# A change to a kernel

A Trainium2 kernel in raw Bass. Each change is traced through the code before it is run; then its result is given, and at the end why.

## The inputs

From the reference program:

~~~python
D_MODEL = 1024
BATCH = 1
SEQ = 1024
DEPTH = 1
ATT_HEADS = 8
ATT_HEAD_DIM = 64
ATT_WIDTH = ATT_HEADS * ATT_HEAD_DIM
Q_BLOCK = 128
CONV_WIDTH = 512
CONV_TAPS = 31
SC_WIDTH = 512
SC_TAPS = 3
N_BRANCH = 3
_IN_SIZES = (ATT_WIDTH, ATT_WIDTH, ATT_WIDTH, ATT_HEADS,
             CONV_WIDTH, CONV_WIDTH, SC_WIDTH, SC_WIDTH, SC_WIDTH)
IN_COLS = sum(_IN_SIZES)
IN_SPLITS = [sum(_IN_SIZES[:i + 1]) for i in range(len(_IN_SIZES) - 1)]
N_EXPERTS = 32
N_GROUPS = 8
EXPERTS_PER_GROUP = N_EXPERTS // N_GROUPS
TOP_K = 2
EXPERT_FF = 512
DISPATCH_BLOCK = 256
DEEPNORM_ALPHA = (2 * DEPTH) ** 0.25
DEEPNORM_BETA = (8 * DEPTH) ** -0.25
LN_EPS = 1e-5
kernel_name = "fox_conformer_shortconv_grouped_moe_deepnorm"
_drawn_inputs = setup_inputs
def setup_inputs(seed: int = 0) -> dict:
    key = jax.random.key(seed)
    ks = jax.random.split(key, 24)
    f32 = jnp.float32
    L, D = DEPTH, D_MODEL
    nrm = lambda k, shape: jax.random.normal(k, shape, f32)
    x = nrm(ks[0], (BATCH, SEQ, D))
    w_in = nrm(ks[1], (L, D, IN_COLS)) * D ** -0.5
    b_forget = 3.0 + 0.1 * nrm(ks[2], (L, ATT_HEADS))
    conv_w = nrm(ks[3], (L, CONV_TAPS, CONV_WIDTH)) * CONV_TAPS ** -0.5
    conv_b = 0.02 * nrm(ks[4], (L, CONV_WIDTH))
    conv_ln_g = 1.0 + 0.02 * nrm(ks[5], (L, CONV_WIDTH))
    conv_ln_b = 0.02 * nrm(ks[6], (L, CONV_WIDTH))
    sc_w = nrm(ks[7], (L, SC_TAPS, SC_WIDTH)) * SC_TAPS ** -0.5
    w_branch = nrm(ks[8], (L, N_BRANCH, ATT_WIDTH, D)) * (ATT_WIDTH ** -0.5 * DEEPNORM_BETA)
    w_gate = nrm(ks[9], (L, N_BRANCH, D, D)) * D ** -0.5
    b_gate = 0.02 * nrm(ks[10], (L, N_BRANCH, D))
    w_out = nrm(ks[11], (L, D, D)) * (D ** -0.5 * DEEPNORM_BETA)
    ln1_g = 1.0 + 0.02 * nrm(ks[12], (L, D))
    ln1_b = 0.02 * nrm(ks[13], (L, D))
    w_up = nrm(ks[14], (L, N_EXPERTS, D, 2 * EXPERT_FF)) * D ** -0.5
    w_down = nrm(ks[15], (L, N_EXPERTS, EXPERT_FF, D)) * (EXPERT_FF ** -0.5 * DEEPNORM_BETA)
    ln2_g = 1.0 + 0.02 * nrm(ks[16], (L, D))
    ln2_b = 0.02 * nrm(ks[17], (L, D))
    w_router = nrm(ks[18], (D, N_EXPERTS)) * D ** -0.5
    b_router = 0.01 * nrm(ks[19], (N_EXPERTS,))
    return {"x": x, "w_in": w_in, "b_forget": b_forget, "conv_w": conv_w,
            "conv_b": conv_b, "conv_ln_g": conv_ln_g, "conv_ln_b": conv_ln_b,
            "sc_w": sc_w, "w_branch": w_branch, "w_gate": w_gate, "b_gate": b_gate,
            "w_out": w_out, "ln1_g": ln1_g, "ln1_b": ln1_b, "w_up": w_up,
            "w_down": w_down, "ln2_g": ln2_g, "ln2_b": ln2_b,
            "w_router": w_router, "b_router": b_router}
def setup_inputs(seed=0):
    import zlib
    import numpy as np
    out = dict(_drawn_inputs(seed))
    spreads = {}
    factors = {'b_forget': 34.808,
     'conv_b': 3.859,
     'conv_ln_g': 4.329,
     'conv_ln_b': 7.729,
     'b_gate': 5.446,
     'ln2_g': 8.203,
     'ln2_b': 8.23}
    for name, (base, spread) in spreads.items():
        noise = np.random.default_rng([zlib.crc32(name.encode()), seed]).standard_normal(out[name].shape)
        drawn = base * np.exp(spread * noise) if base else spread * noise
        out[name] = __import__('jax').numpy.asarray(drawn.astype(out[name].dtype))
    for name, factor in factors.items():
        out[name] = (out[name] * factor).astype(out[name].dtype)
    return out
~~~

## The kernel

This version passes the check below. Parts that the changes do not touch are left out, as marked.

~~~python
import numpy as np
import concourse.bass as bass
from concourse import mybir
from contextlib import ExitStack
FP32 = mybir.dt.float32
FP32R = mybir.dt.float32r
BF16 = mybir.dt.bfloat16
I32 = mybir.dt.int32
ALU = mybir.AluOpType
ACT = mybir.ActivationFunctionType
AX = mybir.AxisListType
P = 128
# ... lines 13 to 17 left out
HEADS, DH = 8, 64
W = 512
CT = W // P
# ... lines 21 to 26 left out
RING = 4
# ... lines 28 to 56 left out
PAIRS = []
for _r in range(CT):
    PAIRS += [("h", "c", _r), ("b", "q", _r)] + ([("a", "g", _r + 1)] if _r + 1 < CT else []) + [("k", "v", _r)]
NP = len(PAIRS)
UNITS = 7
FIRST = 4
LO_DVE = ()
COL = dict(g=G0, a=A0, c=C0, h=H0, b=B0, q=Q0, k=K0, v=V0)
CB = FIRST + NP * UNITS
GT = 2 * KT
CC = CB + 2 * GT
# ... lines 68 to 78 left out
POST = [1 + sum(POSTS[_p[0]] for _p in PAIRS[:_s + 1]) for _s in range(NP)]
TAPS_AFTER = dict(h=(0, 0, 2, 1, 2, 1, 1), b=(0, 2, 2, 1, 2, 1, 1), a=(1, 2, 1, 1, 2, 1, 1), k=(1, 2, 2, 1, 2, 1, 1))
TAPS = [(0, 1, 2, 1, 1, 0, 0), (0, 0, 1, 1, 2, 1, 1)] + [TAPS_AFTER[PAIRS[_s - 1][0]] for _s in range(2, NP)]
# ... lines 82 to 85 left out
ACT_OUT = [1 + sum(_p[1] in "gq" for _p in PAIRS[:_s + 1]) for _s in range(NP)]
def program(nc, x, w_in, b_forget, conv_w, conv_b, conv_ln_g, conv_ln_b, sc_w,
# ... lines 88 to 95 left out
    with ctx:
# ... lines 97 to 119 left out
        w_raw = at("w_raw", [P, RING, KC, P], FP32, 144)
        w_hi = at("w_hi", [P, RING, KC, P], FP32R, 152)
        w_lo = at("w_lo", [P, RING, KC, P], FP32R, 160)
# ... lines 123 to 262 left out
        raw_in = [sem(f"raw_in{i}") for i in range(RING)]
        hi_ok = sem("hi_ok")
        lo_ok = sem("lo_ok")
        w_used = sem("w_used")
        lo_pool, w_sum, p1_ok, c_add, act_out, post = (sem(n) for n in ("lo_pool", "w_sum", "p1_ok", "c_add", "act_out", "post"))
        conv_chain = sem("conv_chain")
        sc_out, conv_out, conv_in, sc_in = sem("sc_out"), sem("conv_out"), sem("conv_in"), sem("sc_in")
        qkv_out = sem("qkv_out")
        qk_in, v_in, aug_in = sem("qk_in"), sem("v_in"), [sem("aug_in0"), sem("aug_in1")]
        qk_h, qk_l = sem("qk_h"), sem("qk_l")
# ... lines 273 to 333 left out
        def chunk(s, j):
            return FIRST + s * UNITS + j
# ... lines 336 to 339 left out
        def by_pool(c):
            return FIRST <= c < CB and (c - FIRST) % UNITS not in LO_DVE
        def wait_lo(e, c):
            if by_pool(c):
                e.wait_ge(lo_pool, sum(by_pool(i) for i in range(c + 1)))
            else:
                e.wait_ge(lo_ok, sum(not by_pool(i) for i in range(min(c + 1, CB))) + max(c + 1 - CB, 0))
        def whole(c):
            if c < FIRST:
                return w_raw[:, c]
            if c >= CB:
                return w_raw[:, c % RING]
            s, j = (c - FIRST) // UNITS, (c - FIRST) % UNITS
            return (w_raw[:, 0], w_s1[:], w_s2[:], w_raw[:, 2], w_raw[:, 1], w_s1[:], w_raw[:, 3] if s % 2 == 0 else w_far[:])[j]
        def raw_loads(c):
            return 1 if c < FIRST else 1 + NP + (c - CB) // RING + 1
# ... lines 356 to 360 left out
        def _(sp):
            def load_x(t):
                sp.dma_start(x_raw[:, t, :], x[0, t * P:(t + 1) * P, :]).then_inc(tile_in[t], 16)
            def raw(c):
                if c < FIRST:
                    half = c % 2
                    src = w_in[0, half * KC * P:(half + 1) * KC * P, (G0, A0)[c // 2]:(G0, A0)[c // 2] + P]
                elif c < CC:
                    m, half = (c - CB) // 2, (c - CB) % 2
                    src = w_gate[0, 1 + m // KT, half * KC * P:(half + 1) * KC * P, m % KT * P:(m % KT + 1) * P]
                else:
                    kind, j, half = STREAM[c - CC]
                    if kind == "g":
                        src = w_gate[0, 0, half * KC * P:(half + 1) * KC * P, j * P:(j + 1) * P]
                    else:
                        src = w_branch[0, j // KT, :, j % KT * P:(j % KT + 1) * P]
                if c >= CB + RING:
                    wait_lo(sp, c - RING)
                elif c >= CB:
                    wait_lo(sp, chunk(NP - 1, (0, 4, 3, 6)[c % RING]))
                    sp.wait_ge(w_sum, SUMS0 + 4 * NP)
                sp.dma_start(w_raw[:, c % RING], src.rearrange("(k p) n -> p k n", p=P)).then_inc(raw_in[c % RING], 16)
            def load_pair(s):
                one, two, i = PAIRS[s]
                def block(dst, kind, half, done):
                    col = COL[kind] + i * P
                    sp.dma_start(dst, w_in[0, half * KC * P:(half + 1) * KC * P, col:col + P].rearrange("(k p) n -> p k n", p=P)).then_inc(done, 16)
                if s:
                    wait_lo(sp, chunk(s - 1, 0))
                    sp.wait_ge(w_sum, SUMS0 + 4 * s - 1)
                else:
                    wait_lo(sp, 0)
                block(w_raw[:, 0], one, 0, raw_in[0])
                if s > 1:
                    wait_lo(sp, chunk(s - 2, 6))
                elif s == 0:
                    wait_lo(sp, 3)
                block(whole(chunk(s, 6)), two, 1, raw_in[3])
                if s:
                    wait_lo(sp, chunk(s - 1, 3))
                    sp.wait_ge(w_sum, SUMS0 + 4 * s)
                else:
                    wait_lo(sp, 2)
                block(w_raw[:, 2], one, 1, raw_in[2])
                if s:
                    wait_lo(sp, chunk(s - 1, 4))
                else:
                    wait_lo(sp, 1)
                block(w_raw[:, 1], two, 0, raw_in[1])
            def store_pair(s):
                one, two, i = PAIRS[s]
                if one == "b":
                    sp.wait_ge(act_out, ACT_OUT[s])
                    sp.dma_start(qkv_d[0, i * P:(i + 1) * P, :], qs[0][:]).then_inc(qkv_out, 16)
                    sp.wait_ge(post, POST[s])
                    sp.dma_start(sc_d[i * P:(i + 1) * P, :], sc1[:]).then_inc(sc_out, 16)
                elif one == "k":
                    sp.wait_ge(c_add, added(s, "c12"))
                    sp.dma_start(qkv_d[1, i * P:(i + 1) * P, :], qs[1][:]).then_inc(qkv_out, 16)
                    sp.wait_ge(c_add, added(s, "c21"))
                    sp.dma_start(qkv_d[2, i * P:(i + 1) * P, :], qs[0][:]).then_inc(qkv_out, 16)
            def store_conv(i):
                sp.wait_ge(conv_chain, (i + 1) * CTAPS)
                sp.dma_start(conv_d[i * P:(i + 1) * P, :], cst[:]).then_inc(conv_out, 16)
            def store_forget():
                sp.wait_ge(f_dve, 6)
                for side, row, src in ((0, 0, f_hi), (0, 1, f_lo), (0, 2, fc), (0, 3, fc),
                                       (1, 0, fe), (1, 1, fe), (1, 2, f_hi), (1, 3, f_lo)):
                    sp.dma_start(forget_d[:, side, row, :], src[:].bitcast(FP32)).then_inc(forget_out, 16)
            def load_qk(h):
                i, u = h // 2, h % 2
                if h >= 1:
                    sp.wait_ge(qk_l, 2 * h)
                    sp.wait_ge(qk_h, 3 * h)
                for s, dst in ((0, q_raw), (1, k_raw)):
                    for half in range(2):
                        sp.dma_start(dst[half * DH:(half + 1) * DH, :], qkv_d[s, i * P + u * DH:i * P + (u + 1) * DH, :]).then_inc(qk_in, 16)
            def load_v(i):
                if i >= 1:
                    sp.wait_ge(v_t, 2 * i)
                if i == CT - 1:
                    sp.wait_ge(qkv_out, 16 * 3 * CT)
                sp.dma_start(vt_raw[:], qkv_d[2, i * P:(i + 1) * P, :]).then_inc(v_in, 16)
            for t in range(4):
                load_x(t)
            raw(0)
            raw(1)
            for t in range(4, TT):
                load_x(t)
            raw(2)
            raw(3)
            for lo, hi, src in ((ROW_CONVW, ROW_SCW, conv_w[0]), (ROW_SCW, ROW_CONVB, sc_w[0]), (ROW_CONVB, ROW_LNG, conv_b),
                                (ROW_LNG, ROW_LNB, conv_ln_g), (ROW_LNB, ROW_BGATE, conv_ln_b),
                                (ROW_BGATE, ROWS, b_gate[0].rearrange("n (h w) -> (n h) w", w=W))):
                sp.dma_start(rows[lo:hi, :], src).then_inc(rows_in, 16)
            sp.dma_start(wf_raw[:], w_in[0, :, F0:A0].rearrange("(k p) n -> p k n", p=P),
                         allow_slow_non_contiguous=True).then_inc(wf_in, 16)
# ... lines 458 to 478 stand in the diff
            for n in range(STEPS):
                m, q = n // 4, n % 4
                if n % TT == 6 and n // TT + 2 < HEADS:
                    load_qk(n // TT + 2)
                if n % (2 * TT) == 4 and n // (2 * TT) + 1 < HEADS // 2:
                    load_v(n // (2 * TT) + 1)
                if q < 2:
                    raw(CB + 2 * (m + 2) + q)
            def load_wo(k):
                if k >= 3:
                    sp.wait_ge(wo_l, k - 2)
                sp.dma_start(wo_raw[:, k % 3, :], w_out[0, k * P:(k + 1) * P, :]).then_inc(wo_in[k % 3], 16)
            def load_gate(t):
                sp.wait_ge(merge_ok, t - 1)
                sp.dma_start(gate_s[t % 2][:], gates_d[t - KT]).then_inc(gate_in[t % 2], 16)
            for c in range(CC + 4, CE + 6):
                if c < CE:
                    raw(c)
                if c == CC + 6:
                    sp.wait_ge(o_ok, 4 * HEADS)
                    sp.wait_ge(conv_out, 16 * CT)
                    sp.dma_start(conv[:], conv_d.rearrange("(j p) n -> p j n", p=P)).then_inc(conv_in, 16)
                if c == CC + 9:
                    sp.wait_ge(br_l, CT)
                    for k in range(3):
                        load_wo(k)
                t = c - 5 - POS["b", KT, 0] + KT
                if KT <= t < NBR * KT:
                    load_gate(t)
                if t == KT + 1:
                    sp.dma_start(sc_raw[:], sc_d.rearrange("(j p) n -> p j n", p=P)).then_inc(sc_in, 16)
                if KT + 3 <= t < 2 * KT:
                    load_wo(t - KT)
            sp.wait_ge(wo_l, KT)
            sp.dma_start(w_rt[:], w_router.rearrange("(k p) n -> p k n", p=P)).then_inc(par6_in, 16)
            sp.dma_start(b_rt[:], b_router).then_inc(par6_in, 16)
            sp.wait_ge(w_used, POS["b", 2 * KT - 1, 0] + 1 + RING)
            sp.dma_start(lng1[:], ln1_g[0].partition_broadcast(P)).then_inc(par6_in, 16)
            sp.dma_start(lnb1[:], ln1_b[0].partition_broadcast(P)).then_inc(par6_in, 16)
            def fetch(k):
                b, i = (0, k) if k < UPT // 2 else ((k + 2) // 6, (k + 2) % 6)
                if k >= RRAW:
                    sp.wait_ge(e_all, 2 * (k - RRAW + 1))
                if i < UPT // 2:
                    src = w_up[0, b, 2 * i * P:2 * (i + 1) * P, :]
                else:
                    src = w_down[0, b - 1, (2 * i - UPT) * P:(2 * i + 2 - UPT) * P, :]
                sp.dma_start(e_raw[k % RRAW][:], src.rearrange("(k p) n -> p k n", p=P)).then_inc(eraw_in[k % RRAW], 16)
            for t in range(2):
                sp.dma_start(x_res[t][:], x[0, t * P:(t + 1) * P, :]).then_inc(xres_in[t], 16)
            sp.wait_ge(merge_ok, NBR * KT)
            for dst, src in ((gcol, ln1_g), (bcol, ln1_b)):
                sp.dma_start(dst[:], src[0].rearrange("(k p) -> p k", p=P), allow_slow_non_contiguous=True).then_inc(par6_in, 16)
            for t in range(TT):
                if t + 2 < TT:
                    sp.wait_ge(y1_ok, t + 1)
# ... lines 535 to 590 left out
        def _(pool):
# ... lines 592 to 615 left out
            def w_sums(s, m):
                if m == 1:
                    pool.wait_ge(raw_in[1], 16 * (s + 2))
                    pool.wait_ge(raw_in[3], 16 * (s + 2))
                    if s:
                        wait_lo(pool, chunk(s - 1, 5))
                    ins = nc.gpsimd.tensor_tensor(w_s1[:], w_raw[:, 1], whole(chunk(s, 6)), ALU.add)
                elif m == 2:
                    pool.wait_ge(raw_in[0], 16 * (s + 2))
                    pool.wait_ge(w_sum, SUMS0 + 4 * s + 1)
                    if s:
                        wait_lo(pool, chunk(s - 1, 2))
                    ins = nc.gpsimd.tensor_tensor(w_s2[:], w_s1[:], w_raw[:, 0], ALU.subtract)
                elif m == 3:
                    ins = nc.gpsimd.tensor_tensor(w_raw[:, 1], w_raw[:, 0], w_raw[:, 1], ALU.subtract)
                else:
                    pool.wait_ge(raw_in[2], 16 * (s + 2))
                    wait_lo(pool, chunk(s, 1))
                    ins = nc.gpsimd.tensor_tensor(w_s1[:], w_raw[:, 2], w_s2[:], ALU.subtract)
                ins.then_inc(w_sum, 1)
            def split_w(c):
                if by_pool(c):
                    pool.wait_ge(hi_ok, c + 1)
                    nc.gpsimd.tensor_tensor(w_lo[:, c % RING], whole(c), w_hi[:, c % RING], ALU.subtract).then_inc(lo_pool, 1)
            def split_qk(h):
                u = h % 2
                pool.wait_ge(qk_h, 3 * h + 2)
                nc.gpsimd.tensor_tensor(k_two[u][DH:P, :], k_raw[DH:P, :], k_two[u][DH:P, :], ALU.subtract).then_inc(qk_l, 1)
                nc.gpsimd.tensor_tensor(q_low[u][0:DH, :], q_raw[0:DH, :], q_dup[u][0:DH, :], ALU.subtract).then_inc(qk_l, 1)
            def load_aug(h):
                if h >= 2:
                    pool.wait_ge(s_ok, TT * (h - 1))
                for s, dst in ((0, q_low[h % 2]), (1, k_aug[h % 2])):
                    pool.dma_start(dst[DH:AUG, :], forget_d[h, s]).then_inc(aug_in[h % 2], 16)
            def store_gate(m):
                pool.wait_ge(tanh_ok, 2 * m + 4)
                pool.dma_start(gates_d[m], gate_t[m % 2][:]).then_inc(gate_out[m % 2], 16)
            for t in range(4):
                whole_x(t)
            for u in range(4):
                x_sums(u)
            for m in (1, 2, 3):
                w_sums(0, m)
            for c in range(FIRST, FIRST + 3):
                split_w(c)
            pool.wait_ge(xt_l, TT + 16)
            nc.gpsimd.memset(upad[0][:, 0:CTAPS - 1], 0.0).then_inc(consts, 1)
            nc.gpsimd.memset(hpad[:, 0:STAPS - 1], 0.0).then_inc(consts, 1)
            for s in range(NP):
                for j in range(UNITS):
                    if chunk(s, j + 3) < CB:
                        split_w(chunk(s, j + 3))
                    if j == 0:
                        w_sums(s, 4)
                    if 3 <= j <= 5 and s + 1 < NP:
                        w_sums(s + 1, j - 2)
# ... lines 672 to 677 stand in the diff
            def clear_p(n, done):
                r = ORDER[n % TT]
                for i, p in enumerate((pt_hi, pt_lo)):
                    if done + i:
                        pool.wait_ge(p_zero, done + i)
                    nc.gpsimd.memset(p[n % 2][:, r + 1, 0:P].bitcast(FP32), 0.0).then_inc(p_zero, 1)
            pool.wait_ge(w_used, RING + CB)
            pool.wait_ge(post, POST[-1])
            pool.wait_ge(c_add, added(NP - 1, "c21"))
            pool.wait_ge(qk_l, 2)
            for i, n in enumerate((2, 5, 1)):
                clear_p(n, 2 * i)
            for n in range(STEPS):
                if n % TT == 2 and n > TT:
                    pool.wait_ge(o_ok, attended(n - 3) + 1)
                    pool.wait_ge(qk_l, 2 * (n // TT + 1))
                    clear_p(n - 1, 4 + 4 * (n // TT))
                if n % TT == 5:
                    pool.wait_ge(o_ok, attended(n - 3) + 1)
                    pool.wait_ge(qk_l, 2 * min(n // TT + 2, HEADS))
                    clear_p(n + 1, 6 + 4 * (n // TT))
                if n % TT == 0 and 2 <= n // TT + 1 < HEADS:
                    load_aug(n // TT + 1)
                if n % 4 == 1 and n >= 4:
                    store_gate(n // 4 - 1)
                if n % TT == 3 and n // TT + 1 < HEADS:
                    pool.wait_ge(p_zero, 6 + 4 * (n // TT))
                    split_qk(n // TT + 1)
            store_gate(GT - 1)
            pool.wait_ge(wo_l, KT)
            def steps(dst, pattern, base, channel_multiplier):
                nc.gpsimd.iota(dst, pattern, base=base, channel_multiplier=channel_multiplier,
                               allow_small_or_imprecise_dtypes=True).then_inc(r_const, 1)
            pool.wait_ge(merge_ok, NBR * KT)
            steps(gneg[:], [[-1, NG]], NG, 0)
            steps(lij[:], [[0, GRP], [1, EPG], [-1, EPG]], 0, 0)
            steps(biota[:], [[1, NOV]], NE, 0)
            steps(iota_p[:], [[1, P]], 0, 0)
            steps(tokm[:], [[P, TT]], -NO_TOK, 1)
            steps(expert_i[:], [[1, NBLK]], 0, 0)
            nc.gpsimd.memset(one_b[:], 1.0).then_inc(r_const, 1)
            nc.gpsimd.memset(ones_e[:], 1.0).then_inc(r_const, 1)
            nc.gpsimd.memset(one_f[:], 1.0).then_inc(r_const, 1)
            nc.gpsimd.memset(prev_b[:, 0, :], 0.0).then_inc(r_const, 1)
            pool.wait_ge(r_const, 10)
            nc.gpsimd.affine_select(out=tri_b[:], in_=one_b[:], compare_op=ALU.is_ge, fill=0.0,
                                    base=-1, pattern=[[1, P]], channel_multiplier=-1).then_inc(r_const, 1)
            def store_z(t):
                pool.dma_start(z_d[bass.ds(t * P, P), 0:D], x1_scaled[:]).then_inc(z_init, 16)
                pool.dma_start(z_d[bass.ds(t * P, P), D:D + 1], x1_sum[:, bass.ds(t, 1)], allow_slow_non_contiguous=True).then_inc(z_init, 16)
            with nc.gpsimd.Fori(0, TT - 1) as t:
                pool.wait_ge(x1s_ok, t + 1)
                pool.sem_inc(passed, 1)
                store_z(t)
            pool.wait_ge(y_mm, TT)
            nc.gpsimd.memset(xg[:], 0.0).then_inc(xg_zero, 1)
# ... lines 734 to 787 left out
        def _(pe):
# ... lines 789 to 797 left out
            pe.sem_inc(w_used, RING)
# ... lines 799 to 811 left out
            def in_mm(c, cut):
                half = c % 2
                return product(lambda h, n: ps[:, 2 * (c // 2) + h, :],
                               [(lambda k, w=w: w[:, c % RING, k - half * KC, :], lambda k, a, b, v=v: v[:, k, a:b])
                                for w, v in ((w_hi, xt_hi), (w_hi, xt_lo), (w_lo, xt_hi))],
                               range(half * KC, (half + 1) * KC), cut, half == 0, (0, 1) if half else ())
            def pair_mm(s, j):
                c, bank = chunk(s, j), bank_of(s, j)
                for k in range(KC):
                    for n, (w, p) in enumerate(PARTS):
# ... lines 822 to 825 left out
                        last = nc.tensor.matmul(ps[:, bank, :], w[:, c % RING, k, :], mv, start=k == 0 and n == 0,
                                                stop=k == KC - 1 and n == PASSES - 1)
                last.then_inc(w_used, 1)
# ... lines 829 to 853 left out
            for c in range(FIRST):
                in_mm(c, HALVES[1:]).then_inc(w_used, 1)
# ... lines 856 to 869 left out
            for s in range(NP):
                for j in range(UNITS):
# ... lines 872 to 887 left out
                    wait_lo(pe, chunk(s, j))
                    pair_mm(s, j)
            def scores(n):
# ... lines 891 to 898 left out
                elif n == 0:
                    pe.wait_ge(c_add, added(NP - 1, "c12"))
                else:
                    pe.wait_ge(c_add, added(NP - 1, "c21"))
# ... lines 903 to 938 left out
            def gate_half(n):
                m, h, j = n // 4, n % 4 // 2, n % 2
                c = CB + 2 * m + j
# ... lines 942 to 945 left out
                last = product(lambda _, w: ps[:, 6 + h, :],
                               [(lambda k, w=w: w[:, c % RING, k - j * KC, :], lambda k, a, b, v=v: v[:, k, a:b])
                                for w, v in ((w_hi, xt_hi), (w_hi, xt_lo), (w_lo, xt_hi))],
                               range(j * KC, (j + 1) * KC), (HALVES[h],), j == 0, (h,) if j else ())
                if h == 1:
                    last.then_inc(w_used, 1)
# ... lines 952 to 963 left out
            def gate_mm(i, half):
# ... lines 965 to 973 left out
                product(lambda h, n: ps[:, g_bank(i) + h, :],
                        [(lambda k, w=w: w[:, c % RING, k - half * KC, :], lambda k, a, b, v=v: v[:, k, a:b])
                         for w, v in ((w_hi, xt_hi), (w_hi, xt_lo), (w_lo, xt_hi))],
                        range(half * KC, (half + 1) * KC), HALVES, half == 0, (0, 1) if half else ()).then_inc(w_used, 1)
            def branch_mm(t):
# ... lines 979 to 990 left out
                product(lambda h, n: ps[:, b_bank(t) + h, :],
                        [(lambda k, w=w: w[:, c % RING, k, :], lambda k, a, b, v=v: v[:, k, a:b])
                         for w, v in ((w_hi, bh), (w_hi, bl), (w_lo, bh))],
                        range(CT), HALVES, True, (0, 1)).then_inc(w_used, 1)
# ... lines 995 to 1181 left out
            for s in range(DNT):
                weights(item(last_b + 1, s), UPT + s, (ht_hi, ht_lo), s, 0, DNT)
        @block.scalar
        def _(act):
            act.sem_inc(tanh_ok, 2)
            act.sem_inc(ye_ok, 1)
            def first_out():
                act.wait_ge(w_used, 2 + RING)
                act.wait_ge(wf_ok, 2)
                nc.scalar.activation(sg[:], flat(0), ACT.Sigmoid).then_inc(act_out, 1)
            def split_w(c):
                if FIRST <= c < CB:
                    s, j = (c - FIRST) // UNITS, (c - FIRST) % UNITS
                    if j in (0, 3, 6):
                        act.wait_ge(raw_in[(0, 2, 3)[j // 3]], 16 * (s + 2))
                    else:
                        act.wait_ge(w_sum, SUMS0 + 4 * s + {1: 1, 2: 2, 4: 3, 5: 4}[j])
                else:
                    act.wait_ge(raw_in[c % RING], 16 * raw_loads(c))
                act.wait_ge(w_used, c + 1)
                nc.scalar.activation(w_hi[:, c % RING], whole(c), ACT.Copy).then_inc(hi_ok, 1)
            def split_t(u, m):
                if m < 2:
                    act.wait_ge(c_add, 2 * u + m + 1)
                else:
                    act.wait_ge(w_sum, 4 + 2 * u + m - 1)
                nc.scalar.activation(ts[:, m, 0, :, u * P:(u + 1) * P], t_raw[m][u % 2][:], ACT.Copy).then_inc(xt_h, 1)
            def keep(s):
                act.wait_ge(w_used, RING + chunk(s, 0) + 1)
                if s:
                    act.wait_ge(c_add, added(s - 1, "c11"))
                else:
                    act.wait_ge(xt_l, TT + 16)
                nc.scalar.activation(p1s[:], ps[:, bank_of(s, 0), :], ACT.Copy).then_inc(p1_ok, 1)
            def second(s):
                kind = PAIRS[s][1]
                if kind in "gq":
                    act.wait_ge(c_add, added(s, "c21"))
                    nc.scalar.activation(dest(s, 1), dest(s, 1), ACT.Sigmoid if kind == "g" else ACT.Copy,
                                         scale=DH ** -0.5 if kind == "q" else 1.0).then_inc(act_out, 1)
            def split_x_in(t):
                act.wait_ge(xt_t, t + 1)
                nc.scalar.activation(xt_hi[:, :, t * P:(t + 1) * P], tiles(x_bank(t)), ACT.Copy).then_inc(xt_h, 1)
            def forget(part):
                if part == 0:
                    act.wait_ge(f_mm, 1)
                    act.wait_ge(w_sum, SUMS0)
                    nc.scalar.activation(fe[:], flat(6)[FLO:FLO + HEADS, :], ACT.Identity, bias=bf[:]).then_inc(f_act, 1)
                elif part == 1:
                    act.wait_ge(f_mm, 2)
                    nc.scalar.activation(fe[:], fz[:], ACT.Abs).then_inc(f_act, 1)
                elif part == 2:
                    act.wait_ge(f_act, 2)
                    nc.scalar.activation(fc[:], fe[:], ACT.Exp, scale=-1.0).then_inc(f_act, 1)
                else:
                    act.wait_ge(f_act, 3)
# ... lines 1238 to 1244 stand in the diff
                if part == 0:
                    nc.scalar.activation(q_dup[u][:], q_raw[:], ACT.Copy).then_inc(qk_h, 1)
                elif part == 1:
                    nc.scalar.activation(k_two[u][:], k_raw[:], ACT.Copy).then_inc(qk_h, 1)
                else:
                    nc.scalar.activation(k_aug[u][0:DH, :], k_raw[0:DH, :], ACT.Copy).then_inc(qk_h, 1)
            for t in range(4):
                split_x_in(t)
# ... lines 1253 to 1260 stand in the diff
            for u in range(4):
                for m in range(4):
                    split_t(u, m)
                if u == 1:
                    act.wait_ge(wf_in, 32)
                    nc.scalar.activation(wf_two[:, :, 0:HEADS], wf_raw[:], ACT.Copy).then_inc(wf_ok, 1)
            first_out()
            for c in range(FIRST, FIRST + 3):
                split_w(c)
            for s in range(NP):
                for j in range(UNITS):
                    if j == 1:
                        keep(s)
                    if chunk(s, j + 3) < CB + 2:
                        split_w(chunk(s, j + 3))
                    if s == 0 and j in (0, 2, 3, 4):
# ... lines 1277 to 1284 stand in the diff
                if n == 1:
                    act.wait_ge(sc_out, 16 * CT)
                nc.scalar.activation(prob[n % 2][:, 0:cut], s_bank(n)[:, 0:cut], ACT.Exp,
                                     bias=rmax[:, n % 2:n % 2 + 1], accum_out=rsum[:, n % 2:n % 2 + 1]).then_inc(exp_ok, 1)
            def split_pt(n):
                r = ORDER[n % TT]
                act.wait_ge(t_ok, n + 1)
                nc.scalar.activation(pt_hi[n % 2][:, 0:ntiles(r), (r % 2) * P:(r % 2 + 1) * P], tiles(4)[:, 0:ntiles(r), :],
                                     ACT.Copy).then_inc(pt_h, 1)
            def output(n):
                u, j = n // TT % 2, attended(n)
                act.wait_ge(o_ok, j + 1)
                if j >= 2:
                    act.wait_ge(o_sum, j - 1)
                nc.scalar.activation(o_half[u * DH:(u + 1) * DH, j % 2, :], o_bank(j)[(1 - u) * DH:(2 - u) * DH, :], ACT.Copy).then_inc(o_up, 1)
            def split_v(i, half):
                act.wait_ge(v_t, 2 * i + 2 - half)
                if i == 0:
                    act.wait_ge(qkv_out, 16 * 3 * CT)
                nc.scalar.activation(v_two[:, half * KC:(half + 1) * KC, 0:4:3, :],
                                     tiles(4)[:, KC:2 * KC, :].rearrange("p k (u d) -> p k u d", d=DH), ACT.Copy).then_inc(v_h, 1)
            def gate_tanh(m, h):
                if h == 0:
                    act.wait_ge(g_mm, m + 1)
                else:
                    act.wait_ge(w_used, CB + 2 * m + 2 + RING)
                if h == 0 and m >= 2:
                    act.wait_ge(gate_out[m % 2], 16 * (m // 2))
                if m == 1:
                    act.wait_ge(conv_out, 16 * CT)
                b = ROW_BGATE * CT + (m // KT + 1) * 2 * CT + m % KT
                nc.scalar.activation(gate_t[m % 2][:, h * HALF:(h + 1) * HALF], ps[:, 6 + h, :], ACT.Tanh, scale=0.5,
                                     bias=cols[:].rearrange("p r j -> p (r j)")[:, b:b + 1]).then_inc(tanh_ok, 1)
            for n in range(STEPS + 2):
                i, g, m, q = n // (2 * TT), n % (2 * TT), n // 4, n % 4
                if n >= 2:
                    split_pt(n - 2)
                if n < STEPS:
                    exponential(n)
                if n >= 3 and (n - 3) % TT in PAIRED:
                    output(n - 3)
                if n < STEPS and g in (1, 3):
                    split_v(i, 1 if g == 1 else 0)
                if n < STEPS and q == 2:
                    gate_tanh(m, 0)
                if q == 0 and m >= 1:
                    gate_tanh(m - 1, 1)
                if n < STEPS and q < 2:
                    split_w(CB + 2 * (m + 1) + q)
                if 1 <= n % TT <= 3 and n // TT + 1 < HEADS:
                    split_qk(n // TT + 1, n % TT - 1)
            def gate(i):
                act.wait_ge(w_used, POS["g", i, 1] + 1 + RING)
                if i >= 2:
                    act.wait_ge(merge_ok, i - 1)
                if i == 0:
                    act.wait_ge(gate_out[0], 16 * GT // 2)
# ... lines 1342 to 1349 left out
            split_w(CC + 2)
            split_w(CC + 3)
            split_w(CC + 4)
            gate(0)
            split_w(CC + 5)
# ... lines 1355 to 1359 left out
            for p, (kind, j, half) in enumerate(STREAM):
# ... lines 1361 to 1364 left out
                if CC + p + 4 < CE:
                    split_w(CC + p + 4)
# ... lines 1367 to 1512 left out
        def _(dve):
# ... lines 1514 to 1541 left out
            def first_out():
                dve.wait_ge(w_used, 4 + RING)
# ... lines 1544 to 1546 left out
            def split_w(c):
                dve.wait_ge(hi_ok, c + 1)
                nc.vector.tensor_tensor(w_lo[:, c % RING], whole(c), w_hi[:, c % RING], ALU.subtract).then_inc(lo_ok, 1)
# ... lines 1550 to 1562 left out
            def add(s, name):
                one, two, i = PAIRS[s]
                j, held, dst = {"u2": (2, p1s[:], u23[:]), "u4": (1, u23[:], u4s[:]), "c11": (3, p1s[:], dest(s, 0)[:, 0:HALF]),
                                "u3": (4, u23[:], u23[:]), "c22": (1, u23[:], dest(s, 1)[:, HALF:SEQ]),
                                "c12": (5, u4s[:], dest(s, 0)[:, HALF:SEQ]), "c21": (6, u23[:], dest(s, 1)[:, 0:HALF])}[name]
                dve.wait_ge(w_used, RING + chunk(s, j) + 1)
                if name == "u2":
                    dve.wait_ge(p1_ok, s + 1)
                    if s:
                        dve.wait_ge(c_add, added(s - 1, "c21"))
                elif name in ("u4", "u3", "c22"):
                    dve.wait_ge(c_add, added(s, {"u4": "u2", "u3": "u4", "c22": "u3"}[name]))
                kind = one if name in ("c11", "c12") else two if name in ("c22", "c21") else ""
                if kind in ("b", "q"):
                    dve.wait_ge(forget_out, 128)
                    dve.wait_ge(*((sc_out, 16 * i) if kind == "b" else (qkv_out, 48 * i)))
                elif kind in ("k", "v"):
                    dve.wait_ge(qkv_out, 48 * i + (16 if kind == "v" else 0))
                nc.vector.tensor_tensor(dst, ps[:, bank_of(s, j), :], held, ALU.add).then_inc(c_add, 1)
            def finish(s, part, link):
                one, two, i = PAIRS[s]
                if one == "a" and part == 2:
                    dve.wait_ge(act_out, ACT_OUT[s])
                    link(nc.vector.tensor_tensor(dest(s, 0), dest(s, 0), sg[:], ALU.mult))
                elif one in "bh" and part == 0:
                    dve.wait_ge(c_add, added(s, "c21"))
                    link(nc.vector.tensor_tensor(dest(s, 0), dest(s, 0), (scacc if one == "b" else cbuf)[:], ALU.mult))
                if one == "h" and part == 0:
                    dve.wait_ge(consts, 11)
                    link(nc.vector.tensor_scalar(scacc[:], hpad[:, 0:SEQ], col(ROW_SCW, i), None, ALU.mult))
                elif one == "h" and part == 1:
                    for j in range(1, STAPS):
                        link(nc.vector.scalar_tensor_tensor(scacc[:], hpad[:, j:j + SEQ], col(ROW_SCW + j, i), scacc[:], ALU.mult, ALU.add))
            def tap(n, link):
                i, j = n // CTAPS, n % CTAPS
                src = upad[(i + 1) % 2][:, j:j + SEQ]
                if j == 0:
                    link(nc.vector.tensor_scalar(flat(4), src, col(ROW_CONVW, i), col(ROW_CONVB, i), ALU.mult, ALU.add))
                elif j < CTAPS - 1:
                    link(nc.vector.scalar_tensor_tensor(flat(4), src, col(ROW_CONVW + j, i), flat(4), ALU.mult, ALU.add))
                else:
                    if i:
                        dve.wait_ge(conv_out, 16 * i)
                    link(nc.vector.scalar_tensor_tensor(cst[:], src, col(ROW_CONVW + j, i), flat(4), ALU.mult, ALU.add))
            f_link = Chain(f_dve)
            def forget(part):
                if part == 0:
                    dve.wait_ge(f_act, 4)
                    f_link(nc.vector.scalar_tensor_tensor(fz[:], fz[:], 0.0, fe[:], ALU.min, ALU.subtract))
                    f_link(nc.vector.memset(fe[:], 1.0))
                elif part == 1:
                    f_link(nc.vector.tensor_tensor_scan(fc[:], fe[:], fz[:], 0.0, ALU.mult, ALU.add))
                elif part == 2:
                    f_link(nc.vector.tensor_copy(f_hi[:], fc[:]))
                    f_link(nc.vector.tensor_tensor(f_lo[:], fc[:], f_hi[:], ALU.subtract))
                    f_link(nc.vector.memset(fc[:], -1.0))
            for t in range(4):
                split_x_in(t)
            split_w(0)
# ... lines 1622 to 1629 stand in the diff
            split_x_in(7)
            split_t(0)
            x_sums(2)
            split_t(1)
            dve.wait_ge(wf_ok, 1)
            nc.vector.tensor_tensor(wf_two[:, :, FLO:], wf_raw[:], wf_two[:, :, 0:HEADS], ALU.subtract).then_inc(wf_ok, 1)
            x_sums(3)
            split_t(2)
            split_t(3)
            first_out()
            for c in range(FIRST, FIRST + 3):
                if not by_pool(c):
                    split_w(c)
            columns()
            conv_link, post_link = Chain(conv_chain), Chain(post, 1)
            done, ready = 0, 1
            for s in range(NP):
                for j in range(UNITS):
                    if j == 0 and s:
                        add(s - 1, "c21")
                    if j == 3:
                        add(s, "u2")
                        add(s, "u4")
                    elif j == 4:
                        add(s, "c11")
                    elif j == 5:
                        add(s, "u3")
                        add(s, "c22")
                    elif j == 6:
                        add(s, "c12")
                    if j < 3 and s:
                        finish(s - 1, j, post_link)
                        if j == 2 and PAIRS[s - 1][0] == "a":
                            ready += 1
                    c = chunk(s, j + 3)
                    if c < CB and not by_pool(c):
                        split_w(c)
                    if s == 0 and j == 1:
                        dve.wait_ge(f_act, 1)
                        nc.vector.tensor_tensor(fz[:], flat(6)[0:HEADS, :], fe[:], ALU.add).then_inc(f_mm, 1)
                    if (s, j) in ((0, 5), (0, 6), (1, 0)):
                        forget(((0, 5), (0, 6), (1, 0)).index((s, j)))
                    for _ in range(TAPS[s][j]):
                        if done < ready * CTAPS:
                            tap(done, conv_link)
                            done += 1
                assert PAIRS[s][0] != "a" or done >= (PAIRS[s][2] - 1) * CTAPS
            add(NP - 1, "c21")
            while done < CT * CTAPS:
                tap(done, conv_link)
                done += 1
            split_w(CB)
            split_w(CB + 1)
            def maximum(n):
                dve.wait_ge(s_ok, n + 1)
                nc.vector.tensor_reduce(rmax[:, n % 2:n % 2 + 1], s_bank(n)[:, 0:ntiles(ORDER[n % TT]) * P], AX.X, ALU.max,
# ... lines 1686 to 1702 left out
            def output(n):
                head, r, j = n // TT, ORDER[n % TT], attended(n)
                u = head % 2
                part = slice(u * DH, (u + 1) * DH)
                dve.wait_ge(o_up, j + 1)
                a = r // 2 * 2 * P
                nc.vector.tensor_tensor(o_att[part, head // 2, a:a + 2 * P], o_bank(j)[part, :], o_half[part, j % 2, :], ALU.add).then_inc(o_sum, 1)
            for n in range(STEPS + 2):
# ... lines 1711 to 1721 left out
                if n < STEPS and q < 2:
                    split_w(CB + 2 * (m + 1) + q)
# ... lines 1724 to 1726 left out
            def merge(t):
                dve.wait_ge(w_used, POS["b", t, 0] + 1 + RING)
# ... lines 1729 to 1742 left out
            split_w(CC + 2)
            split_w(CC + 3)
            split_w(CC + 4)
            split_w(CC + 5)
# ... lines 1747 to 1753 left out
            for p, (kind, j, half) in enumerate(STREAM):
# ... lines 1755 to 1758 left out
                if CC + p + 4 < CE:
                    split_w(CC + p + 4)
# ... lines 1761 to 1938 left out
            def overflow(part):
                if part == 0:
# ... lines 1941 to 1943 left out
                elif part == 1:
# ... lines 1945 to 1947 left out
                elif part == 2:
# ... lines 1949 to 1953 left out
                elif part == 3:
# ... lines 1955 to 1957 left out
                elif part == 4:
# ... lines 1959 to 1962 left out
                elif part == 5:
                    route(V.tensor_tensor(oh_base[:], flat_oh(slice(0, TT)), base_e.unsqueeze(1).unsqueeze(1).to_broadcast([P, TOPK, TT, NE]), ALU.mult))
                    route(V.tensor_reduce(blk_o[:], oh_base[:], AX.X, ALU.add))
                elif part == 6:
# ... lines 1967 to 2057 left out
~~~

## The check

Each version is built for the chip and then run in the instruction-level simulator with its race detector on. The run must end, and the outputs must be finite and agree with the reference within bounds. A version can fail by a data race, a semaphore race, a deadlock, NaN or inf, wrong values, a read of memory that it has not written, or a refusal by the build. The simulator fills memory that was never written with NaN and refuses most reads of bytes that still belong to an earlier tile.

## Change 1, to the kernel above

~~~diff
--- before.py
+++ after.py
@@ -458,21 +458,20 @@
             sp.dma_start(bf[:], b_forget.rearrange("a h -> h a"), allow_slow_non_contiguous=True).then_inc(wf_in, 16)
             load_pair(0)
             for s in range(NP):
+                if s + 1 < NP:
+                    load_pair(s + 1)
                 if s == 1:
                     store_forget()
-                if s + 1 < NP:
-                    load_pair(s + 1)
-                else:
-                    for c in range(CB, CB + RING):
-                        raw(c)
-                    sp.wait_ge(qkv_out, 16 * 3 * (CT - 1))
-                    sp.wait_ge(w_used, RING + chunk(s, 1) + 1)
-                    load_qk(0)
-                    load_v(0)
                 if s:
                     store_pair(s - 1)
                 if s in CONV_STORE:
                     store_conv(CONV_STORE[s])
+            sp.wait_ge(qkv_out, 16 * 3 * (CT - 1))
+            sp.wait_ge(w_used, RING + chunk(NP - 1, 1) + 1)
+            load_qk(0)
+            load_v(0)
+            for c in range(CB, CB + RING):
+                raw(c)
             store_conv(CT - 1)
             store_pair(NP - 1)
             load_qk(1)
@@ -672,6 +671,7 @@
             pool.wait_ge(forget_out, 128)
             pool.wait_ge(w_used, RING + chunk(NP - 1, 2) + 1)
             load_aug(0)
+            wait_lo(pool, CB - 1)
             split_qk(0)
             pool.wait_ge(w_used, RING + chunk(NP - 1, 4) + 1)
             load_aug(1)
@@ -1238,7 +1238,7 @@
                     nc.scalar.activation(fe[:], fc[:], ACT.Ln, bias=1.0).then_inc(f_act, 1)
             def split_qk(h, part):
                 u = h % 2
-                if part == 0:
+                if part == 0 or h == 0:
                     act.wait_ge(qk_in, 64 * (h + 1))
                     if h >= 2:
                         act.wait_ge(s_ok, TT * (h - 1))
@@ -1253,8 +1253,8 @@
             split_w(0)
             split_w(1)
             split_x_in(4)
+            split_w(2)
             split_x_in(5)
-            split_w(2)
             split_x_in(6)
             split_w(3)
             split_x_in(7)
@@ -1277,8 +1277,8 @@
                         forget((0, 2, 3, 4).index(j))
                     if j == 1 and s:
                         second(s - 1)
-                    if s == NP - 1 and j >= 4:
-                        split_qk(0, j - 4)
+                    if s == NP - 1 and 3 <= j <= 5:
+                        split_qk(0, (1, 0, 2)[j - 3])
             def exponential(n):
                 cut = ntiles(ORDER[n % TT]) * P
                 act.wait_ge(max_ok, n + 1)
@@ -1622,8 +1622,8 @@
             split_w(1)
             split_x_in(4)
             x_sums(0)
+            split_w(2)
             split_x_in(5)
-            split_w(2)
             x_sums(1)
             split_x_in(6)
             split_w(3)
~~~

### Trace

1. The diff, hunk by hunk.
 - SP queue, pair loop: `load_pair(s + 1)` moves ahead of `store_forget()`. The `else` body leaves the loop: `load_qk(0)`, `load_v(0)`, then `raw(CB..CB+3)` now follow the last iteration's `store_pair(NP - 2)` and any `store_conv`. Touches `q_raw`, `k_raw`, `vt_raw`, `w_raw[0..3]`, `qk_in`, `v_in`, `raw_in`.
 - Pool: `wait_lo(pool, CB - 1)` before `split_qk(0)`.
 - Activation `split_qk`: the `qk_in` wait covers every part when h is 0.
 - Activation prologue: `split_w(2)` before `split_x_in(5)`.
 - Activation last pair: parts (1, 0, 2) at j = 3, 4, 5 instead of (0, 1, 2) at j = 4, 5, 6.
 - Vector prologue: `split_w(2)` before `split_x_in(5)`.

2. Constants. CT = 4 gives pairs h,b,a,k three times and h,b,k once, so NP = 15 and UNITS = 7. FIRST = 4, so CB = 4 + 105 = 109. The last pair is s = 14, ("k","v",3). With `LO_DVE = ()`, `(c - FIRST) % UNITS not in ()` is always true, so Pool makes every low part from 4 to 108 and `wait_lo(e, 108)` means `lo_pool >= 105`.

3. `store_forget` after `load_pair(2)`. At s = 1, SP first runs `load_pair(2)`, whose waits are `chunk(1, 0)`, `chunk(0, 6)`, `chunk(1, 3)`, `chunk(1, 4)` and `w_sum` up to SUMS0+8. Does any of this need `forget_out`? `add(s, ...)` waits `forget_out, 128` for kind "b" or "q", and pair 1 is ("b","q",0). The first such add is `add(1, "c11")` at (1, 4). `load_pair(2)` needs the low part of chunk(1,4) = 15, thus `hi_ok >= 16` and the `w_used` wait in `split_w(15)`, `w_used >= 16`, which is the PE finishing with product 11 = chunk(1,0).

4. Can PE reach chunk(1,0) without `forget_out`? It needs pair 0's adds, kinds "h" and "c", for bank reuse; those have no forget wait. Activation issues `split_w(15)` at (1, 1), after `keep(1)`, which waits `w_used >= RING+chunk(1,0)+1 = 16` and `c_add` of (0,c11). Pool's sums w_sums(2, 1..3) in its loop are at s = 1, j = 3..5, behind the `raw_in` waits for `load_pair(2)` itself. SP's `w_sum >= SUMS0+4s` with s = 2 is SUMS0+8. Sums per pair: m 1,2,3 for s, then m 4. SUMS0+4·2-1 is m=3 of pair 1 and SUMS0+8 is m = 4 of pair 1, at Pool (1, 0). Pool (1,0) waits for no load of pair 2. `wait_lo(chunk(1, 4))` is Pool at (1, 1). So at most chunk(1,4) is needed: PE product chunk(1,0), no add of pair 1. The f_dve chain up to 6 is made by Vector at (0,5), (0,6), (1,0), before `add(1,"c11")`. No cycle here.

5. `load_pair(s+1)` for s = 2 onwards keeps its place relative to `store_pair`. For s = 14 no pair was loaded before either. So `store_pair(13)` now runs earlier relative to the raw and qk loads, with no `load_pair` between.

6. The new tail on SP: s = 14 does `store_pair(13)` (pair ("b","q",3)), perhaps `store_conv`, then waits `qkv_out >= 192·3/4`: 16·3·3 = 144, and `w_used >= 4+chunk(14,1)+1 = 4+103+1 = 108`. `qkv_out` counts: pairs i = 0,1,2 give 9 stores = 144; `store_pair(13)` now issues another 16 for q of i = 3 before this wait. Does `qkv_out >= 144` still prove that the first nine landed? The Trainium skill says that two DMAs in flight on one semaphore break exactly this inference: the later DMA's engine completions may fill the count. So the wait can be met with q of i=3 partly counted while `qkv_d[2, ...]` of i = 2 has not fully landed.

7. Is that closed by an ordering already proven? The tenth store is `qkv_d[0, 3]` in `store_pair(13)`. Its own wait is `act_out >= ACT_OUT[13]`. Activation's `second(13)` waits `c_add` of (13,"c21"). For pair 13, `add` with kind "q" waits `qkv_out, 48 * i` = 144 with i = 3, and "b" waits `sc_out, 48`. Vector performs `add(13,"c22")`, which is kind "q", only after `qkv_out >= 144`, at which time only nine stores were issued, because the tenth is behind `act_out`. So all nine landed, transitively: nine stores → `qkv_out` 144 → Vector → `c_add` → Activation → `act_out` → SP → store ten. The data order holds.

8. But is the semaphore wait itself ordered? At SP the wait `>= 144` now stands after the tenth store; the value is already at least 144 by that chain, so the wait is satisfied immediately whichever increments are in flight. A detector that asks whether different increments can meet the wait must see that the first nine are already in SP's past; they are, through `act_out`. The neighbouring code has the same form in `add(14, "c21")`: `qkv_out, 48*3 + 16 = 160` for "v". For pair 14's "c11", "k", wait 144 occurs while store ten may be in flight, equally already satisfied. Vector's past contains the same nine. The form therefore closes by ordering rather than by count.

9. `load_qk(0)` reads `qkv_d[0..1, 0..64]` (i = 0), landed long before. `load_v(0)` reads `qkv_d[2, 0:128]`, also landed. Destinations `q_raw`, `k_raw`, `vt_raw` have addresses in left-out lines. The wait `w_used >= 108` is unchanged, so their earlier occupants were protected by it plus formerly the waits inside `raw(CB..)`. Those were: `wait_lo(sp, chunk(14, 0/4/3/6))` and `w_sum >= SUMS0+60`.

10. Which occupant could be lost with those waits? Candidates are `w_s1`, `w_s2`, `w_far` and pair operands. `wait_lo(pool, CB - 1)` newly placed before Pool's `split_qk(0)` suggests something shared with low-part work. But Pool is the one that writes `lo_pool`; its last increment precedes this in program order, so the wait merely confirms completion, and 105 is reached. At `w_used >= 108`, PE has consumed chunk(14,1) = 103 product, meaning `lo_pool` for 103 = 100. Formerly `raw(CB+3)`'s wait on chunk(14,6) = 108 meant every high and low part, hence every reader of `w_s1`, `w_s2` and `w_far`, was finished before `load_qk(0)` wrote. Now chunks 104 to 108 may still be read: chunk(14,2) `w_s2`, chunk(14,5) `w_s1`, chunk(14,6) `w_raw[:, 3]` since 14 is even.

11. Do `q_raw`, `k_raw` or `vt_raw` overlap these? The `at(...)` lines for them are left out (`w_raw` at 144, `w_hi` at 152, `w_lo` at 160 are shown). `w_far` is used by odd pairs: chunk(13,6) = 101, whose low part is covered by product ≤ 103 done. Its m = 1 sum for pair 13 is earlier too. So overlap with `w_far` would be safe under `w_used >= 108`. The edit keeps this wait and the part order (1, 0, 2) reads `k_raw` first into `k_two[0]`, `q_raw` second into `q_dup[0]`. The destinations matter: `k_two`, `q_dup`, `k_aug` lie at unseen addresses.

12. Activation's timing. In the old code, part 0 first waited `qk_in >= 64`, which SP issued only after chunk(14,6)'s low part. So `q_dup`, `k_two`, `k_aug` were written after all low parts were done. Now part 1 runs at (14,3), right after the `split_w(chunk(14,6))` in the same j; part 0 at j=4, part 2 at j=5. Activation's own `hi_ok` reads of `whole(108)` are issued earlier on this strict FIFO engine. `split_w(108)` waits `w_used >= 109`, so product 104 = chunk(14,2) is complete. Pool low parts 106 to 108 may still be reading `w_raw[:,1]`, `w_s1` (chunk 107) and `w_raw[:,3]`, and Activation has not waited for them. If `k_two[0]` overlaps `w_s1`, this races; `w_s2` (chunk 104) is safe, since product 104 consumed its low part and `split_w(107)` waited for `w_sums(14, 4)`, which reads `w_s2` too. The printed lines cannot settle the addresses. Pool's added wait concerns its in-place write of `k_two[0]` and `q_low[0]`: `q_low[0]` may overlay `w_s1`, and the added wait closes that for Pool.

13. Does the order of parts stay consistent with `qk_h` users? Pool waits `qk_h >= 2` for h = 0, covering parts 1 and 0 in either order. `k_aug` is part 2, third. Reads match. `load_qk(1)` waits `qk_l >= 2`, `qk_h >= 3`. Intact.

14. Deadlock: at (14,3) Activation blocks on `qk_in >= 64`; SP issues it after `w_used >= 108` and `store_pair(13)`. `store_pair(13)` needs `act_out >= ACT_OUT[13]`, from `second(13)` at Activation (14,1), before (14,3), and `post >= POST[13]` from Vector `finish(13, 0..)` at (14,0..2). If `14 in CONV_STORE`, SP also needs `conv_chain`, fed by Vector taps. Vector at (14,3) needs product chunk(14,2), whose operands are in flight; "u2" waits `p1_ok >= 15` by `keep(14)` at Activation (14,1). Vector at (14,5) needs product 106, and its high part, `split_w(106)`, is at Activation (14,1). Vector at (14,6) needs 107, split at (14,2), already issued. All highs are issued before the block, and `wait_lo` is Pool alone. `split_w(CB)` at (14,4) needs `raw_in[CB%4]` from SP, after `load_qk(0)`. That follows the block; SP's raw waits need Pool lows only. No cycle.

15. The raw loads: `raw(109)` to slot 1 waits chunk(14,4); order of waits unchanged. The `split_w(2)` moves: `raw(2)` is loaded after x tiles 4 to 7, so `split_x_in(5)` waits slightly; `raw_loads` is 1; `w_used >= 3` comes from PE's initial RING. SP `load_pair(0)` sits behind `wait_lo(0)`. PE's transpose of tile 5 waits on an x bank freed by an earlier split, not for `raw(2)`. Vector's `split_w(2)` needs `hi_ok >= 3`, made before tile 5 on Activation. Activation needs only the load. Closed.

16. Forecast. Counts, waits and queues close. The riskiest access is the earlier `load_qk(0)` and `k_two[0]` write against late low parts; `w_used >= 108`, `w_used >= 109` through `split_w(108)`, and Pool's `lo_pool >= 105` cover the shown dependencies, with addresses unseen. A pass is the likelier result, with a race over those addresses as the alternative.

Verdict before the run: it passes the check (chance of passing: 66 in 100).

### Result

The version passed the check. It also gave the right result on a Trainium2 chip.

## Why change 1 passed

A near version failed with a data race:

~~~text
RaceCondition: Serialization hazard (Pool instruction with Q7 core 4 reading SBUF partitions 64-79 then Pool instruction with Q7 core 0 reading SBUF partitions 64-79): the earlier instruction is Pool instruction #193 and engine Pool is only synchronized with Pool instructions through #191 when the current instruction issues; two Q7 cores both reading, or both writing, the same 16 SBUF partitions at the same time can corrupt data and hang the Pool engine (seen on trn2 hardware). Make the Pool engine wait for the earlier instruction's completion before it issues the current one.
Earlier instruction:
[cut]
~~~

From that version to this one:

~~~diff
--- before.py
+++ after.py
@@ -672,4 +672,5 @@
             pool.wait_ge(w_used, RING + chunk(NP - 1, 2) + 1)
             load_aug(0)
+            wait_lo(pool, CB - 1)
             split_qk(0)
             pool.wait_ge(w_used, RING + chunk(NP - 1, 4) + 1)
~~~

The place most likely to break is Pool's `split_qk(0)`. Its first instruction works on `k_two[u][DH:P, :]`, so Q7 core 0 handles partitions 64-79. The preceding `split_w` subtracts span all 128 partitions, where core 4 handles 64-79. The message gives the rule: Pool must wait for the earlier instruction to complete. The Trainium skill says that consecutive Pool instructions are no barrier between cores, and asks for a wait where one reads partitions that a different core wrote; it does not state the rule for two reads.

Before the change, SP issued `load_qk(0)` after `raw(111)`, whose `wait_lo` covered chunk(14,6) = 108. `qk_in`, then `qk_h`, carried that completion to Pool. The change puts `load_qk(0)` ahead of the raw loads. Now `qk_h >= 2` covers less: part 0 follows Activation's `split_w(109)`, which needs `raw(109)`, whose only low-part wait is chunk 106's. Pool's own `w_used >= 109` reaches product 104. Low parts 107 and 108 stay open.

`wait_lo(pool, CB - 1)` means `lo_pool >= 105`, so every low part that Pool makes has completed. The near version lacks exactly this line and fails with core 4 then core 0 on 64-79. Pool was synchronized through #191, so #193 is likely chunk 108's subtract and the later instruction likely the first of `split_qk(0)`; the message as cut names neither.

The trace in hindsight. The forecast was right, but the main risk was closed for a wrong cause. Step 10 saw the lost completion wait and treated it as a buffer overlap only.

Step 10, false: "Formerly `raw(CB+3)`'s wait on chunk(14,6) = 108". CB + 3 is 112, and 112 % 4 = 0 picks chunk(14,0); the wait on chunk(14,6) was in `raw(CB+2)`, that is `raw(111)`. Both stood before `load_qk(0)`, so the conclusion that all low parts were finished by then holds.

Step 12, false: "Pool's added wait concerns its in-place write". It concerns two Q7 cores on partitions 64-79, whatever the addresses.

Step 14, false: "SP's raw waits need Pool lows only". `raw(109)` also waits `w_sum >= SUMS0 + 60`, which Pool supplies too, so no cycle follows.

Steps 11, 12 and 16 rested on left-out addresses, and step 15's bank claim on left-out PE lines. Steps 6 to 8 closed the `qkv_out` doubt soundly. The result settles, for the checker, the open overlap doubt of `k_two` with `w_s1` and the deadlock doubt.

To carry over. When a DMA load is moved ahead of waits on Pool's completions, check whether a later Pool instruction starting at partition 64 relied on them to follow full-width Pool instructions; such an instruction needs a wait covering the last of those.
